# A change to a kernel

A Trainium2 kernel in Tile. Each change is traced through the code before it is run; then its result is given, and at the end why.

## The inputs

From the reference program:

~~~python
D_MODEL = 1024
BATCH = 1
SEQ = 512
DEPTH = 2
GRID_W = 64
N_MEM = 256
HEAD_DIM = 64
NA_HEADS = 6
NA_KH = 8
NA_KW = 16
DIL_PAIRS = ((128, 1), (512, 4), (2048, 16))
DIL_HEADS_PER_GROUP = 2
DIL_HEADS = 6
MEM_HEADS = 4
D_A = 384
D_B = 384
D_B_OUT = 128
D_M = 256
N_BRANCH = 3
D_IN = 3 * D_A + 3 * D_B + D_M + N_BRANCH * D_MODEL
D_FF = 2816
CONV_W = 3
Q_BLOCK = 128
RMS_EPS = 1e-6
NEG_INF = -1e30
kernel_name = 'hybrid_na_dilated_mem_encoder'
_drawn_inputs = setup_inputs
def setup_inputs(seed: int = 0) -> dict:
    key = jax.random.key(seed)
    ks = jax.random.split(key, 20)
    f32 = jnp.float32
    def nrm(k, shape, scale):
        return jax.random.normal(k, shape, f32) * scale
    def gain(k, shape):
        return 1.0 + 0.05 * jax.random.normal(k, shape, f32)
    return {
        'x': nrm(ks[0], (BATCH, SEQ, D_MODEL), 1.0),
        'mem': nrm(ks[1], (BATCH, N_MEM, D_MODEL), 1.0),
        'mem_norm_g': gain(ks[2], (D_MODEL,)),
        'g_pre_mix': gain(ks[3], (DEPTH, D_MODEL)),
        'w_in': nrm(ks[4], (DEPTH, D_MODEL, D_IN), D_MODEL ** -0.5),
        'rpb_na': nrm(ks[5], (DEPTH, NA_HEADS, 2 * NA_KH - 1, 2 * NA_KW - 1), 0.5),
        'w_mem_kv': nrm(ks[6], (DEPTH, D_MODEL, 2 * D_M), D_MODEL ** -0.5),
        'b_gate': nrm(ks[7], (DEPTH, N_BRANCH, D_MODEL), 0.1),
        'w_br_a': nrm(ks[8], (DEPTH, D_A, D_MODEL), D_A ** -0.5),
        'w_br_b': nrm(ks[9], (DEPTH, D_B_OUT, D_MODEL), D_B_OUT ** -0.5),
        'w_br_m': nrm(ks[10], (DEPTH, D_M, D_MODEL), D_M ** -0.5),
        'w_out': nrm(ks[11], (DEPTH, D_MODEL, D_MODEL), D_MODEL ** -0.5),
        'g_post_mix': gain(ks[12], (DEPTH, D_MODEL)),
        'g_pre_ffn': gain(ks[13], (DEPTH, D_MODEL)),
        'w_up': nrm(ks[14], (DEPTH, D_MODEL, 2 * D_FF), D_MODEL ** -0.5),
        'conv_w': nrm(ks[15], (DEPTH, CONV_W, 2 * D_FF), CONV_W ** -0.5),
        'conv_b': nrm(ks[16], (DEPTH, 2 * D_FF), 0.02),
        'w_down': nrm(ks[17], (DEPTH, D_FF, D_MODEL), D_FF ** -0.5),
        'g_post_ffn': gain(ks[18], (DEPTH, D_MODEL)),
    }
def setup_inputs(seed=0):
    import zlib
    import numpy as np
    out = dict(_drawn_inputs(seed))
    spreads = {}
    factors = {}
    for name, (base, spread) in spreads.items():
        noise = np.random.default_rng([zlib.crc32(name.encode()), seed]).standard_normal(out[name].shape)
        drawn = base * np.exp(spread * noise) if base else spread * noise
        out[name] = __import__('jax').numpy.asarray(drawn.astype(out[name].dtype))
    for name, factor in factors.items():
        out[name] = (out[name] * factor).astype(out[name].dtype)
    return out
~~~

## The kernel

This version passes the check below.

~~~python
import heapq
import concourse.bass as bass
import concourse.tile as tile
from concourse import mybir
from concourse._compat import with_exitstack
F32 = mybir.dt.float32
F32R = mybir.dt.float32r
AF = mybir.ActivationFunctionType
ALU = mybir.AluOpType
AX = mybir.AxisListType
D_MODEL = 1024
SEQ = 512
GRID_W = 64
N_MEM = 256
NA_HEADS = 6
MEM_HEADS = 4
D_FF = 2816
KD = D_MODEL // 128
NIN = 44
NFF = D_FF // 128
RMS_EPS = 1e-6
BIG = 1e30
HALVES = (slice(0, 256), slice(256, 512))
FULL = slice(0, 512)
FIRST = (0, 3, 6, 1, 4, 7)
ORDER = mybir.DependencyInfo(mybir.DependencyClass.NoSync, mybir.DependencyReason.DATA)
V_PRE, V_POST, V_PREF, V_POSTF, V_BG, V_CW, V_CB = 0, 8, 16, 24, 32, 56, 188
V_N = 232
LAT_QK, LAT_SM, LAT_T = 1.0, 4.5, 1.5
STEP_A, STEP_B, STEP_M = 9.0, 12.0, 8.0
class Woven:
    def __init__(self, tc):
        self.tc, self.nc = tc, tc.nc
        self.clk, self.seq = 0.0, 0
        self.jobs, self.waiting, self.flags = [], [], set()
        self.prev, self.busy = None, False
    def pe(self, inst, cost):
        ins = inst.ins
        if self.prev is not None:
            self.tc.add_manual_dep(ins, self.prev.name, ORDER, reason="issue order")
        self.prev = ins
        self.clk += cost
    def spawn(self, gen, delay=0.0):
        self.seq += 1
        heapq.heappush(self.jobs, (self.clk + delay, self.seq, gen))
    def _step(self):
        due, _, gen = heapq.heappop(self.jobs)
        self.clk = max(self.clk, due)
        self.busy = True
        got = next(gen, None)
        self.busy = False
        if got is None:
            return
        if isinstance(got, str):
            if got in self.flags:
                self.spawn(gen)
            else:
                self.waiting.append((got, gen))
        else:
            self.spawn(gen, got)
    def tick(self):
        while not self.busy and self.jobs and self.jobs[0][0] <= self.clk:
            self._step()
    def give(self, flag):
        self.flags.add(flag)
        for f, gen in [w for w in self.waiting if w[0] == flag]:
            self.spawn(gen)
        self.waiting = [w for w in self.waiting if w[0] != flag]
    def need(self, *flags):
        for f in flags:
            while f not in self.flags:
                self._step()
@with_exitstack
def tile_hybrid_encoder(ctx, tc, xT, memT, memg, vecs, rpb, w_in, w_kv, w_bra, w_brb, w_brm,
                        w_out, w_up, w_down, c_ident, c_mask, c_tab0, c_tab1, out):
    nc = tc.nc
    depth = w_in.shape[0]
    const = ctx.enter_context(tc.tile_pool(name="const", bufs=1))
    wp = ctx.enter_context(tc.tile_pool(name="wp", bufs=3))
    mp = ctx.enter_context(tc.tile_pool(name="mp", bufs=38))
    hp = ctx.enter_context(tc.tile_pool(name="hp", bufs=16))
    tp = ctx.enter_context(tc.tile_pool(name="tp", bufs=2))
    sp = ctx.enter_context(tc.tile_pool(name="sp", bufs=12))
    ps_mm = ctx.enter_context(tc.tile_pool(name="ps_mm", bufs=3, space=bass.MemoryType.PSUM))
    ps_s = ctx.enter_context(tc.tile_pool(name="ps_s", bufs=2, space=bass.MemoryType.PSUM))
    ps_t = ctx.enter_context(tc.tile_pool(name="ps_t", bufs=2, space=bass.MemoryType.PSUM))
    ps_o = ctx.enter_context(tc.tile_pool(name="ps_o", bufs=1, space=bass.MemoryType.PSUM))
    uid, last_copy = [0], [None]
    wv = Woven(tc)
    def nm(s):
        uid[0] += 1
        return f"{s}_{uid[0]}"
    def big(dt=F32R, shape=(128, 512)):
        return mp.tile(list(shape), dt, tag="m", name=nm("m"))
    def htile(dt=F32R, shape=(128, 512)):
        return hp.tile(list(shape), dt, tag="h", name=nm("h"))
    def ktile(dt=F32R, shape=(128, 512)):
        return tp.tile(list(shape), dt, tag="ka", name=nm("ka"), bufs=6)
    def ytile(shape=(128, 512)):
        return tp.tile(list(shape), F32, tag="y", name=nm("y"), bufs=8)
    def small(tag, bufs, shape=(128, 256)):
        return tp.tile(list(shape), F32, tag=tag, name=nm(tag), bufs=bufs)
    def smalls(n=2):
        return sp.tile([128, n], F32, tag="st", name=nm("st"))
    def mmbank(shape=(128, 512)):
        return ps_mm.tile(list(shape), F32, tag="mm", name=nm("mm"))
    def sbank(shape=(128, 512)):
        return ps_s.tile(list(shape), F32, tag="s", name=nm("s"))
    def tbank(shape=(128, 512)):
        return ps_t.tile(list(shape), F32, tag="pt", name=nm("pt"))
    def obank(p=64):
        return ps_o.tile([p, 512], F32, tag="o", name=nm("o"))
    def f32(ap):
        return ap.bitcast(F32)
    xs = [const.tile([128, 4, 512], F32, name=f"x{i}") for i in range(2)]
    x = [xs[k // 4][:, k % 4, :] for k in range(KD)]
    def load_x(half):
        for i in range(2):
            nc.sync.dma_start(out=xs[i][:, :, half], in_=xT[:, 4 * i:4 * i + 4, half])
    load_x(HALVES[0])
    ident = const.tile([128, 128], F32, name="ident")
    nc.scalar.dma_start(out=ident, in_=c_ident)
    vec = const.tile([128, depth, V_N], F32, name="vec")
    nc.scalar.dma_start(out=vec, in_=vecs)
    mg = const.tile([128, KD], F32, name="mg")
    nc.scalar.dma_start(out=mg, in_=memg)
    mean = const.tile([128, 1], F32, name="mean")
    nc.gpsimd.memset(mean, 1.0 / D_MODEL)
    ones = const.tile([128, 128], F32, name="ones")
    nc.gpsimd.memset(ones, 1.0)
    eps = const.tile([128, 1], F32, name="eps")
    nc.gpsimd.memset(eps, RMS_EPS)
    zero = const.tile([128, 8], F32, name="zero")
    nc.gpsimd.memset(zero, 0.0)
    mask = const.tile([128, 3, 256], F32, name="mask")
    nc.gpsimd.dma_start(out=mask, in_=c_mask)
    tab0 = const.tile([128, 2, 515], F32, name="tab0")
    nc.gpsimd.dma_start(out=tab0, in_=c_tab0)
    tab1 = const.tile([128, 2, 256], F32, name="tab1")
    nc.gpsimd.dma_start(out=tab1, in_=c_tab1)
    def split(src, hi, lo, eng=None):
        last_copy[0] = nc.scalar.copy(hi, src).ins
        (eng or nc.vector).tensor_sub(lo, src, f32(hi))
    def weights(src, K, C, slot=None, eng=None):
        raw = wp.tile([128, K, C], F32, tag="wraw", name=nm("wraw"))
        nc.sync.dma_start(out=raw, in_=src)
        if slot is None:
            hi = wp.tile([128, K, C], F32R, tag="whi", name=nm("whi"), bufs=2)
            lo = wp.tile([128, K, C], F32R, tag="wlo", name=nm("wlo"), bufs=2)
            split(raw, hi, lo, eng)
            return [(hi[:, k, :], lo[:, k, :]) for k in range(K)]
        n = 512 // C
        w = []
        for k in range(0, K, n):
            c = min(n, K - k)
            hi, lo = slot(F32R, (128, c, C)), slot(F32R, (128, c, C))
            split(raw[:, k:k + c, :], hi, lo, eng)
            w += [(hi[:, i, :], lo[:, i, :]) for i in range(c)]
        return w
    def mm(ps, a, b, first, last, cost):
        wv.pe(nc.tensor.matmul(ps, a, b, start=first, stop=last), cost)
    def mm3(ps, a, b, first, last, n=512):
        (ah, al), (bh, bl) = a, b
        cost = max(n, 256) / 2400.0
        mm(ps, ah, bh, first, False, cost)
        mm(ps, ah, bl, False, False, cost)
        mm(ps, al, bh, False, last, cost)
    def transposes(ps, srcs):
        for i, s in enumerate(srcs):
            wv.pe(nc.tensor.transpose(ps[:, 128 * i:128 * i + 128], s, ident), 0.11)
    def linear(ps, w, rhs, cols=FULL, c0=0, k0=0, total=None):
        n = len(w)
        total = total or n
        for k in range(n):
            mm3(ps, [t[:, c0:c0 + 128] for t in w[k]], [t[:, cols] for t in rhs[k0 + k]],
                k0 + k == 0, k0 + k == total - 1, cols.stop - cols.start)
            wv.tick()
    def transpose_split(srcs, slot=big):
        ps = tbank()
        transposes(ps, srcs)
        hi, lo = slot(), slot()
        split(ps, hi, lo)
        return hi, lo
    def sumsq_add(acc, src, first, slot=None):
        if first:
            nc.scalar.activation(acc, src, AF.Square)
        else:
            n = acc.shape[-1]
            sq = slot((128, 256)) if slot else small("sq2", 3) if n == 256 else small("sq", 1, (128, 512))
            nc.scalar.activation(sq, src, AF.Square)
            nc.vector.tensor_add(acc, acc, sq)
    def acctile():
        return small("acc", 2, (128, 512))
    def rstd_job(acc, n, box):
        nb = n // 128
        bank = tbank((128, n + nb))
        pr, pt = bank[:, 0:n], bank[:, n:n + nb]
        for b in range(nb):
            mm(pt[:, b:b + 1], acc[:, 128 * b:128 * b + 128], mean, True, True, 0.11)
        rs = smalls(nb)
        nc.scalar.activation(rs, pt, AF.Sqrt, bias=eps, scale=1.0)
        nc.vector.reciprocal(rs, rs)
        diag = small("h32", 4, (128, n))
        for b in range(nb):
            nc.vector.tensor_scalar_mul(diag[:, 128 * b:128 * b + 128], ident, rs[:, b:b + 1])
        yield 1.2
        mm(pr, ones, diag, True, True, n * 4 / 2400.0)
        box.append(pr)
    def normed(src, g, rs, hi, lo):
        h32 = small("h32", 4)
        nc.vector.scalar_tensor_tensor(out=h32, in0=src, scalar=g, in1=rs, op0=ALU.mult, op1=ALU.mult)
        split(h32, hi, lo)
    def pre_norm_job(l, goff, acc, hs, i):
        half, box = HALVES[i], []
        yield from rstd_job(acc[:, half], 256, box)
        for k in range(KD):
            normed(x[k][:, half], vec[:, l, goff + k:goff + k + 1], box[0], hs[k][0][:, half], hs[k][1][:, half])
        yield 1.2
        wv.give(f"h{l}.{goff}.{i}")
    def post_norm_tile(l, goff, m, ps, og, acc, cols):
        nc.scalar.activation(og[m][:, cols], ps, AF.Copy, scale=vec[:, l, goff + m:goff + m + 1])
        sumsq_add(acc[:, cols], ps, m == 0)
    def end_job(l, goff, og, acc, acc2, i, then):
        half, box = HALVES[i], []
        yield 1.4
        yield from rstd_job(acc[:, half], 256, box)
        for k in range(KD):
            nc.vector.tensor_mul(og[k][:, half], og[k][:, half], box[0])
            nc.vector.tensor_add(x[k][:, half], x[k][:, half], og[k][:, half])
            if acc2 is not None:
                sumsq_add(acc2[:, half], x[k][:, half], k == 0)
            else:
                nc.sync.dma_start(out=out[:, k, half], in_=x[k][:, half])
        if then is not None:
            yield 9.0
            yield from then(i)
    def h_tiles():
        return [(htile(), htile()) for _ in range(KD)]
    def mem_norm_job(l, hm, slot):
        raws = []
        for k2 in range(KD // 2):
            t = slot(F32, (128, 2, N_MEM))
            nc.scalar.dma_start(out=t, in_=memT[:, 2 * k2:2 * k2 + 2, :])
            raws += [t[:, 0, :], t[:, 1, :]]
        acc = small("h32", 4)
        for k in range(KD):
            sumsq_add(acc, raws[k], k == 0)
        yield 14.0
        box = []
        yield from rstd_job(acc, N_MEM, box)
        for k in range(KD):
            t = slot(F32R, (128, 2, N_MEM))
            normed(raws[k], mg[:, k:k + 1], box[0], t[:, 0, :], t[:, 1, :])
            hm.append((t[:, 0, :], t[:, 1, :]))
        yield 1.2
        wv.give(f"mem{l}")
    def mem_v_job(l, ps, vm):
        vT = small("h32", 4)
        nc.scalar.copy(vT, ps)
        yield 0.7
        pt = tbank((128, 2, 128))
        transposes(pt.rearrange("p a b -> p (a b)"), [vT[:, 128 * j:128 * j + 128] for j in range(2)])
        t = big(F32R, (128, 2, 2, 128))
        split(pt, t[:, 0], t[:, 1])
        vm.append(t)
        wv.give(f"vm{l}.{len(vm)}")
    def mem_kv(l, hm, km, vm):
        wv.need(f"mem{l}")
        for m in range(4):
            w = weights(w_kv[l, m], KD, 128)
            ps = mmbank((128, N_MEM))
            linear(ps, w, hm, slice(0, N_MEM))
            if m < 2:
                t = big(F32R, (128, 2, N_MEM))
                split(ps, t[:, 0, :], t[:, 1, :])
                km.append(t)
            else:
                wv.spawn(mem_v_job(l, ps, vm), 0.5)
    def group_weights(srcs, engs):
        return [weights(s, KD, 128, big, e) for s, e in zip(srcs, engs)]
    def group_banks():
        return [mmbank(), mmbank(), sbank(), sbank(), obank(128), tbank()]
    def run_group(grp, hs, half, flag):
        wv.need(flag)
        ws, pss = grp
        for i in range(0, len(ws), 2):
            for k in range(KD):
                rhs = [t[:, half] for t in hs[k]]
                for w, ps in zip(ws[i:i + 2], pss[i:i + 2]):
                    mm3(ps[:, half], w[k], rhs, k == 0, k == KD - 1, 256)
                wv.tick()
    def proj(l, m, hs):
        w = weights(w_in[l, m], KD, 128)
        ps = mmbank()
        linear(ps, w, hs)
        return ps
    def v_job(vT, vs, flag):
        yield 1.0
        vs.append(transpose_split([vT[:, 128 * j:128 * j + 128] for j in range(4)]))
        yield 1.5
        wv.give(flag)
    def softmax_rows(P, S, negmax):
        den = smalls(1)
        nc.scalar.activation(P, S, AF.Exp, bias=negmax, scale=-1.0, accum_out=den)
        nc.vector.reciprocal(den, den)
        nc.vector.tensor_scalar_mul(P, P, den)
    def a_block(ap):
        return ap.rearrange("p (i b c) -> p b i c", i=8, b=4)
    def a_q(ps, qkv):
        hi, lo = big(), big()
        v4 = lambda t: t.rearrange("p (b i c) -> p b i c", b=4, i=8)
        split(a_block(ps), v4(hi), v4(lo))
        qkv[0].append((hi, lo))
    def a_k(ps, qkv):
        kk = [ktile(F32R, (128, 528)) for _ in range(2)]
        for t in kk:
            nc.gpsimd.tensor_copy(t[:, 0:8], zero)
            nc.gpsimd.tensor_copy(t[:, 520:528], zero)
        nc.scalar.activation(kk[0][:, 8:520], ps, AF.Copy, scale=-0.125)
        nc.vector.scalar_tensor_tensor(out=kk[1][:, 8:520], in0=ps, scalar=-0.125, in1=f32(kk[0][:, 8:520]),
                                       op0=ALU.mult, op1=ALU.subtract)
        qkv[1].append(kk)
    def a_v(ps, qkv, flag):
        vT = small("vt", 1, (128, 512))
        ps3 = ps.rearrange("p (r c) -> p r c", r=8)
        vv = vT.rearrange("p (j r c) -> p j r c", j=4, r=8)
        nc.scalar.copy(vv[:, 1:4], ps3[:, :, 8:56].rearrange("p r (j c) -> p j r c", j=3))
        nc.vector.tensor_copy(vv[:, 0, :, 8:16], ps3[:, :, 0:8])
        nc.vector.tensor_copy(vv[:, 0, :, 0:8], ps3[:, :, 56:64])
        wv.spawn(v_job(vT, qkv[2], flag))
    def kwin(t, b):
        ap = t[:, 16 * b:16 * b + 480]
        return bass.AP(ap.tensor, ap.offset, [list(ap.ap[0]), [16, 2], [64, 8], [1, 16]])
    def a_bias(l, h):
        n01, n2r = ytile((128, 2, 256)), ytile((128, 2, 256))
        raw = n2r[:, 1, :]
        nc.gpsimd.dma_start(out=raw, in_=rpb[l, h])
        neg = (n01[:, 0, :], n01[:, 1, :], n01[:, 1, :], n2r[:, 0, :])
        for c, n in ((0, neg[0]), (1, neg[1]), (2, neg[3])):
            nc.gpsimd.tensor_sub(n, mask[:, c, :], raw)
        return neg
    def a_head_job(l, h, qkv, neg, oa):
        qs, ks, vs = qkv
        pr, row = h // 2, 64 * (h % 2)
        qh, ql = (t[row:row + 64, :] for t in qs[pr])
        kh, kl = (t[row:row + 64, :] for t in ks[pr])
        P = []
        for bp in range(2):
            s = sbank((128, 2, 256))
            for b2 in range(2):
                b = 2 * bp + b2
                qsl = slice(128 * b, 128 * b + 128)
                mm3(s[:, b2, :], (qh[:, qsl], ql[:, qsl]), (kwin(kh, b), kwin(kl, b)), True, True, 256)
            S = ytile((128, 2, 256))
            for b2 in range(2):
                b = 2 * bp + b2
                m = smalls(1)
                nc.vector.tensor_tensor_reduce(out=S[:, b2, :], in0=s[:, b2, :], in1=neg[b],
                                               op0=ALU.add, op1=ALU.min, accum_out=m, scale=1.0, scalar=3e38)
                softmax_rows(S[:, b2, :], S[:, b2, :], m)
                P.append(S[:, b2, :])
            yield LAT_QK if bp == 0 else LAT_SM
        vh, vl = vs[pr]
        c0, c1 = slice(0, 128), slice(128, 256)
        t0 = transpose_split([P[0][:, c0], P[3][:, c1], P[0][:, c1], P[1][:, c0]])
        yield 0.6
        t1 = transpose_split([P[1][:, c1], P[2][:, c0], P[2][:, c1], P[3][:, c0]])
        yield LAT_T
        po = obank()
        po2 = po.rearrange("p (b q) -> p b q", b=4)
        order = ((0, t0, 0, po2[:, 0:4:3, :]), (1, t0, 256, po[:, 0:256]),
                 (2, t1, 0, po[:, 128:384]), (3, t1, 256, po[:, 256:512]))
        order = (order[0], order[2], order[1], order[3])
        for j, t, off, dst in order:
            vsl = slice(128 * j + row, 128 * j + row + 64)
            rhs = [u[:, off:off + 256] for u in t]
            if j == 0:
                rhs = [u.rearrange("p (b q) -> p b q", b=2) for u in rhs]
            mm3(dst, (vh[:, vsl], vl[:, vsl]), rhs, j == 0, j == 3, 256)
        if h % 2 == 0:
            oa.append((big(), big()))
        dh, dl = oa[pr]
        src = po2.rearrange("p b (i c) -> p b i c", i=8)
        a, b_ = a_block(dh[row:row + 64, :]), a_block(dl[row:row + 64, :])
        nc.scalar.copy(a, src)
        nc.vector.tensor_sub(b_, src, f32(a))
        yield 1.5
        wv.give(f"oa{l}.{h}")
    def b_cls(ap):
        return ap.rearrange("p (j r) -> p r j", r=4)
    def r3(t):
        return t.rearrange("p (r j) -> p r j", r=4)
    def b_q(ps, qkv):
        hi, lo = big(), big()
        nc.scalar.activation(r3(hi), b_cls(ps), AF.Copy, scale=-0.125)
        nc.vector.scalar_tensor_tensor(out=r3(lo), in0=b_cls(ps), scalar=-0.125, in1=f32(r3(hi)),
                                       op0=ALU.mult, op1=ALU.subtract)
        qkv[0].append((hi, lo))
    def b_k(g, ps, qkv):
        hi, lo = big(), big()
        if g == 0:
            split(ps, hi, lo)
        else:
            split(b_cls(ps), r3(hi), r3(lo))
        qkv[1].append((hi, lo))
    def b_v(g, ps, qkv, flag):
        vT = small("vt", 1, (128, 512))
        if g == 0:
            nc.scalar.copy(vT, ps)
        else:
            nc.scalar.copy(r3(vT), b_cls(ps))
        wv.spawn(v_job(vT, qkv[2], flag))
    def b_job(l, sl, cp, qkv, po, ob):
        qs, ks, vs = qkv
        row = 64 * sl
        P, S1 = [], ytile((128, 2, 256))
        for c2 in range(2):
            r = 2 * cp + c2
            rsl = slice(128 * r, 128 * r + 128)
            S = ytile()
            s0 = sbank()
            mm3(s0, [t[row:row + 64, rsl] for t in qs[0]], [t[row:row + 64, :] for t in ks[0]], True, True)
            m0, m1 = smalls(1), smalls(1)
            nc.vector.tensor_tensor_reduce(out=S, in0=s0, in1=tab0[:, sl, 3 - r:515 - r],
                                           op0=ALU.add, op1=ALU.min, accum_out=m0, scale=1.0, scalar=3e38)
            s1 = sbank((128, 2, 128))
            for g in (1, 2):
                mm3(s1[:, g - 1, :], [t[row:row + 64, rsl] for t in qs[g]], [t[row:row + 64, rsl] for t in ks[g]],
                    True, True, 128)
            nc.vector.tensor_tensor_reduce(out=S1[:, c2, :], in0=s1.rearrange("p a b -> p (a b)"), in1=tab1[:, sl, :],
                                           op0=ALU.add, op1=ALU.min, accum_out=m1, scale=1.0, scalar=3e38)
            nc.vector.tensor_tensor(out=m0, in0=m0, in1=m1, op=ALU.min)
            d0, d1 = smalls(1), smalls(1)
            nc.scalar.activation(S, S, AF.Exp, bias=m0, scale=-1.0, accum_out=d0)
            nc.scalar.activation(S1[:, c2, :], S1[:, c2, :], AF.Exp, bias=m0, scale=-1.0, accum_out=d1)
            nc.vector.tensor_add(d0, d0, d1)
            nc.vector.reciprocal(d0, d0)
            nc.vector.tensor_scalar_mul(S, S, d0)
            nc.vector.tensor_scalar_mul(S1[:, c2, :], S1[:, c2, :], d0)
            P.append([S[:, 128 * i:128 * i + 128] for i in range(4)]
                     + [S1[:, c2, 128 * i:128 * i + 128] for i in range(2)])
            yield LAT_QK if c2 == 0 else LAT_SM
        tt = []
        for i in range(3):
            tt.append(transpose_split([P[c2][2 * i + a] for a in range(2) for c2 in range(2)]))
            yield 0.6 if i < 2 else LAT_T
        for kt in range(4):
            vsl = slice(128 * kt + row, 128 * kt + row + 64)
            off = 256 * (kt % 2)
            mm3(po[:, 256 * cp:256 * cp + 256], [t[:, vsl] for t in vs[0]], [t[:, off:off + 256] for t in tt[kt // 2]],
                kt == 0 and cp == 0, False, 256)
        for g in (1, 2):
            for c2 in range(2):
                r = 2 * cp + c2
                vsl = slice(128 * r + row, 128 * r + row + 64)
                off = 256 * (g - 1) + 128 * c2
                mm3(po[:, 128 * r:128 * r + 128], [t[:, vsl] for t in vs[g]], [t[:, off:off + 128] for t in tt[2]],
                    False, cp == 1 and g == 2 and c2 == 1, 128)
        if cp == 1:
            dh, dl = ob
            src = r3(po)
            a, b_ = b_cls(dh[row:row + 64, :]), b_cls(dl[row:row + 64, :])
            nc.scalar.copy(a, src)
            nc.vector.tensor_sub(b_, src, f32(a))
            yield 1.5
            wv.give(f"ob{l}.{sl}")
    def m_q(ps, qm):
        hi, lo = ktile(), ktile()
        nc.scalar.activation(hi, ps, AF.Copy, scale=-0.125)
        nc.vector.scalar_tensor_tensor(out=lo, in0=ps, scalar=-0.125, in1=f32(hi), op0=ALU.mult, op1=ALU.subtract)
        qm.append((hi, lo))
    def m_head_job(l, h, qm, km, vm, om):
        pr, row = h // 2, 64 * (h % 2)
        kk = [km[pr][row:row + 64, i, :] for i in range(2)]
        P = []
        for qp in range(2):
            s = sbank((128, 2, 256))
            for q2 in range(2):
                qsl = slice(128 * (2 * qp + q2), 128 * (2 * qp + q2) + 128)
                mm3(s[:, q2, :], [t[row:row + 64, qsl] for t in qm[pr]], kk, True, True, 256)
            m = smalls(2)
            nc.vector.tensor_reduce(out=m, in_=s, op=ALU.min, axis=AX.X)
            S = ytile((128, 2, 256))
            for q2 in range(2):
                softmax_rows(S[:, q2, :], s[:, q2, :], m[:, q2:q2 + 1])
                P.append(S[:, q2, :])
            yield LAT_QK if qp == 0 else LAT_SM
        tt = []
        for kt in range(2):
            tt.append(transpose_split([P[q][:, 128 * kt:128 * kt + 128] for q in range(4)]))
            yield 0.6 if kt == 0 else LAT_T
        po = obank()
        for kt in range(2):
            mm3(po, (vm[pr][:, 0, kt, row:row + 64], vm[pr][:, 1, kt, row:row + 64]), tt[kt], kt == 0, kt == 1)
        if h % 2 == 0:
            om.append((big(), big()))
        dh, dl = om[pr]
        split(po, dh[row:row + 64, :], dl[row:row + 64, :])
        yield 1.5
        wv.give(f"om{l}.{h}")
    def attention_job(l, qkva, qkvb, qm, km, vm, oa, ob, om):
        neg = a_bias(l, 0)
        for h in range(NA_HEADS):
            yield f"va{l}.{h // 2}"
            nxt = a_bias(l, h + 1) if h + 1 < NA_HEADS else None
            wv.spawn(a_head_job(l, h, qkva, neg, oa))
            neg = nxt
            yield STEP_A
        for g in range(3):
            yield f"vb{l}.{g}"
        yield f"oa{l}.5"
        ob.append((ktile(), ktile()))
        for sl in range(2):
            po = obank()
            for cp in range(2):
                wv.spawn(b_job(l, sl, cp, qkvb, po, ob[0]))
                yield STEP_B
            yield f"ob{l}.{sl}"
        yield f"qm{l}"
        for h in range(MEM_HEADS):
            wv.spawn(m_head_job(l, h, qm, km, vm, om))
            yield STEP_M
    def gated(l, br, m, hs, wbr, c0, ob, acc):
        psg = proj(l, 20 + 8 * br + m, hs)
        gs = ytile()
        c = V_BG + 8 * br + m
        nc.scalar.activation(gs, psg, AF.Sigmoid, bias=vec[:, l, c:c + 1], scale=1.0)
        psb = mmbank()
        linear(psb, wbr, ob, FULL, c0)
        if br == 0:
            nc.vector.tensor_mul(acc[m], psb, gs)
        else:
            nc.vector.tensor_mul(gs, psb, gs)
            nc.gpsimd.tensor_add(acc[m], acc[m], gs)
    def conv(l, m, ps):
        y = ytile()
        col = lambda o: vec[:, l, o + m:o + m + 1]
        nc.scalar.activation(y, ps, AF.Identity, bias=col(V_CB), scale=col(V_CW + 44))
        nc.vector.scalar_tensor_tensor(out=y[:, 1:512], in0=ps[:, 0:511], scalar=col(V_CW), in1=y[:, 1:512],
                                       op0=ALU.mult, op1=ALU.add)
        nc.vector.scalar_tensor_tensor(out=y[:, 0:511], in0=ps[:, 1:512], scalar=col(V_CW + 88), in1=y[:, 0:511],
                                       op0=ALU.mult, op1=ALU.add)
        return y
    def sublayer_end(l, goff, w_of, rhs, n_half, then):
        og = [ytile() for _ in range(KD)]
        acc = acctile()
        acc2 = acctile() if then is not None else None
        n0 = KD - n_half
        total = len(rhs)
        def one(m, ps, parts, cols):
            k0 = 0
            for w in parts:
                w = w()
                linear(ps, w, rhs, cols, 0, k0, total)
                k0 += len(w)
            post_norm_tile(l, goff, m, ps, og, acc, cols)
        for m in range(n0):
            one(m, mmbank(), w_of(m, None), FULL)
        ws = {m: [p() for p in w_of(m, m - n0)] for m in range(n0, KD)}
        for i, half in enumerate(HALVES):
            for m in (range(n0, KD) if i == 0 else range(KD - 1, n0 - 1, -1)):
                one(m, mmbank()[:, :256], [lambda w=w: w for w in ws[m]], half)
            wv.spawn(end_job(l, goff, og, acc, acc2, i, None if then is None else (lambda i: then(acc2, i))))
    V, G = nc.vector, nc.gpsimd
    acc2 = acctile()
    warm = smalls(1)
    nc.scalar.activation(warm, eps, AF.Sqrt)
    for k in range(KD):
        sumsq_add(acc2[:, HALVES[0]], x[k][:, HALVES[0]], k == 0, ytile)
    hs = h_tiles()
    wv.spawn(pre_norm_job(0, V_PRE, acc2, hs, 0))
    gw = group_weights([w_in[0, m] for m in FIRST[:2]], (V, G))
    load_x(HALVES[1])
    wv.need(f"h0.{V_PRE}.0")
    with tc.issue_after(last_copy[0]):
        for k in range(KD):
            sumsq_add(acc2[:, HALVES[1]], x[k][:, HALVES[1]], k == 0, ytile)
    wv.spawn(pre_norm_job(0, V_PRE, acc2, hs, 1), 4.0)
    gw += group_weights([w_in[0, m] for m in FIRST[2:]], (V, G, V, G))
    hm = []
    wv.spawn(mem_norm_job(0, hm, big), 6.0)
    km, vm = [], []
    for l in range(depth):
        pss = group_banks()
        for i in range(2):
            run_group((gw, pss), hs, HALVES[i], f"h{l}.{V_PRE}.{i}")
        if l == 0:
            mem_kv(l, hm, km, vm)
        qkva, qkvb, qm, oa, ob, om = ([], [], []), ([], [], []), [], [], [], []
        wv.spawn(attention_job(l, qkva, qkvb, qm, km, vm, oa, ob, om))
        for pr in range(3):
            for i, evac in enumerate((a_q, a_k, a_v)):
                ps = pss[3 * pr + i] if pr < 2 else proj(l, 3 * i + pr, hs)
                evac(ps, qkva, *([f"va{l}.{pr}"] if i == 2 else []))
        for g in range(3):
            if g > 0:
                wv.need(f"oa{l}.{2 * g - 1}")
            b_q(proj(l, 9 + g, hs), qkvb)
            b_k(g, proj(l, 12 + g, hs), qkvb)
            b_v(g, proj(l, 15 + g, hs), qkvb, f"vb{l}.{g}")
        wv.need(f"oa{l}.5")
        for i in range(2):
            m_q(proj(l, 18 + i, hs), qm)
        wv.give(f"qm{l}")
        acc = [None] * KD
        for m in range(KD):
            if m == 4:
                wv.need(f"ob{l}.1")
            acc[m] = big(F32)
            gated(l, 0, m, hs, weights(w_bra[l, m], 3, 128, big), 0, oa, acc)
        for m in range(KD):
            if m % 4 == 0:
                wb = weights(w_brb[l, m // 4], 1, 512, big)
            gated(l, 1, m, hs, wb, 128 * (m % 4), ob, acc)
        wv.need(*[f"om{l}.{h}" for h in range(MEM_HEADS)])
        ms = []
        for m in range(KD):
            if m % 2 == 0:
                wb = weights(w_brm[l, m // 2], 2, 256, big)
            gated(l, 2, m, hs, wb, 128 * (m % 2), om, acc)
            hi, lo = big(), big()
            split(acc[m], hi, lo)
            ms.append((hi, lo))
        up = (0, 22, 1, 23, 2, 24)
        hs = h_tiles()
        sublayer_end(l, V_POST, lambda m, i: [lambda: weights(w_out[l, m], KD, 128, big if i is not None and i >= 2 else None)],
                     ms, 6, lambda a, i, l=l, hs=hs: pre_norm_job(l, V_PREF, a, hs, i))
        gw = group_weights([w_up[l, m] for m in up], (G,) * 6)
        pss = group_banks()
        for i in range(2):
            run_group((gw, pss), hs, HALVES[i], f"h{l}.{V_PREF}.{i}")
        fs = []
        for j in range(NFF):
            ys = []
            for half in range(2):
                m = j + NFF * half
                if m in up:
                    ps = pss[up.index(m)]
                else:
                    w = weights(w_up[l, m], KD, 128)
                    ps = mmbank()
                    linear(ps, w, hs)
                ys.append(conv(l, m, ps))
            nc.scalar.activation(ys[0], ys[0], AF.Gelu_apprx_tanh)
            nc.vector.tensor_mul(ys[0], ys[0], ys[1])
            hi, lo = (big(), big()) if j < 19 else (ktile(), ktile())
            split(ys[0], hi, lo)
            fs.append((hi, lo))
        def w_of(m, i):
            return [lambda p0=p0, pn=pn: weights(w_down[l, m, :, p0:p0 + pn, :], pn, 128,
                                                 htile if i is not None and (i == 1 or p0 == 16) else None)
                    for p0, pn in ((0, 8), (8, 8), (16, 6))]
        if l == depth - 1:
            sublayer_end(l, V_POSTF, w_of, fs, 2, None)
            while wv.jobs:
                wv._step()
        else:
            hm, km, vm = [], [], []
            wv.spawn(mem_norm_job(l + 1, hm, htile))
            box = []
            def then(a, i, l=l, box=box):
                if i == 0:
                    box.extend(h_tiles())
                return pre_norm_job(l + 1, V_PRE, a, box, i)
            sublayer_end(l, V_POSTF, w_of, fs, 1, then)
            mem_kv(l + 1, hm, km, vm)
            gw = group_weights([w_in[l + 1, m] for m in FIRST], (G,) * 6)
            wv.need(f"h{l + 1}.{V_PRE}.0")
            hs = box
def _consts():
    import numpy as np
    f32 = np.float32
    ident = np.eye(128, dtype=f32)
    mask = np.empty((3, 128, 256), f32)
    for n, b in enumerate((0, 1, 3)):
        c = 16 * b + np.arange(16)
        kc = 16 * b - 8 + np.arange(32)
        start = np.clip(c - 8, 0, GRID_W - 16)[:, None]
        ok = (kc[None, :] >= start) & (kc[None, :] < start + 16)
        ok = np.broadcast_to(ok.reshape(1, 16, 2, 1, 16), (8, 16, 2, 8, 16)).reshape(128, 256)
        mask[n] = np.where(ok, 0.0, BIG)
    mask = np.ascontiguousarray(mask.transpose(1, 0, 2))
    slopes = (f32(2.0) ** (-f32(8.0) * np.arange(1, 7, dtype=f32) / f32(6.0))).astype(f32)
    j = np.arange(128)
    dj = j[:, None] - j[None, :]
    tab0 = np.empty((128, 2, 515), f32)
    tab1 = np.empty((128, 2, 2, 128), f32)
    for s in range(2):
        d = np.abs(np.arange(515)[None, :] - 3 - 4 * j[:, None])
        tab0[:, s] = np.where(d <= 64, slopes[s] * d.astype(f32), BIG)
        d = np.abs(4 * dj).astype(f32)
        tab1[:, s, 0] = np.where(np.abs(dj) <= 64, slopes[2 + s] * d, BIG)
        tab1[:, s, 1] = np.where(dj % 4 == 0, slopes[4 + s] * d, BIG)
    return {"c_ident": ident, "c_mask": mask,
            "c_tab0": tab0, "c_tab1": tab1.reshape(128, 2, 256)}
def _layout(inputs):
    import numpy as np
    g = {k: np.asarray(v) for k, v in inputs.items()}
    L = g["w_in"].shape[0]
    def tiles(w, c):
        d, n = w.shape[1:]
        return np.ascontiguousarray(w.reshape(L, d // 128, 128, n // c, c).transpose(0, 3, 2, 1, 4))
    def cols(v):
        return v.reshape(L, -1, 128)
    a = {}
    a["xT"] = np.ascontiguousarray(g["x"][0].T.reshape(KD, 128, SEQ).transpose(1, 0, 2))
    a["memT"] = np.ascontiguousarray(g["mem"][0].T.reshape(KD, 128, N_MEM).transpose(1, 0, 2))
    a["memg"] = np.ascontiguousarray(g["mem_norm_g"].reshape(KD, 128).T)
    vec = np.concatenate([cols(g["g_pre_mix"]), cols(g["g_post_mix"]), cols(g["g_pre_ffn"]), cols(g["g_post_ffn"]),
                          cols(g["b_gate"]), cols(g["conv_w"]), cols(g["conv_b"])], axis=1)
    a["vecs"] = np.ascontiguousarray(vec.transpose(2, 0, 1))
    pad = np.zeros((L, NA_HEADS, 15, 31 + 32), g["rpb_na"].dtype)
    pad[..., 16:47] = g["rpb_na"]
    i, cc, t, r, c = np.ogrid[:8, :16, :2, :8, :16]
    a["rpb"] = np.ascontiguousarray(pad[:, :, r - i + 7, 16 * t + c - 8 - cc + 31].reshape(L, NA_HEADS, 128, 256))
    a["w_in"] = tiles(g["w_in"], 128)
    a["w_kv"] = tiles(g["w_mem_kv"], 128)
    a["w_bra"] = tiles(g["w_br_a"], 128)
    a["w_brb"] = tiles(g["w_br_b"], 512)
    a["w_brm"] = tiles(g["w_br_m"], 256)
    a["w_out"] = tiles(g["w_out"], 128)
    a["w_up"] = tiles(g["w_up"], 128)
    a["w_down"] = tiles(g["w_down"], 128)
    a.update(_consts())
    return a
_INS = ["xT", "memT", "memg", "vecs", "rpb", "w_in", "w_kv", "w_bra", "w_brb", "w_brm", "w_out", "w_up", "w_down",
        "c_ident", "c_mask", "c_tab0", "c_tab1"]
def kernel(**inputs):
    import numpy as _np
    import concourse.bacc as _bacc
    import concourse.tile as _tile
    from concourse import mybir as _mybir
    from concourse.bass_utils import run_bass_kernel_spmd as _run
    nc = _bacc.Bacc("TRN2", target_bir_lowering=False, num_devices=1)
    laid = _layout(inputs)
    arrays, args = {}, []
    for name in _INS:
        a = laid[name]
        arrays[f"in_{name}_dram"] = a
        args.append(nc.dram_tensor(f"in_{name}_dram", a.shape, _mybir.dt.from_np(a.dtype), kind="ExternalInput").ap())
    args.append(nc.dram_tensor("out_0_dram", (128, KD, SEQ), F32, kind="ExternalOutput").ap())
    with _tile.TileContext(nc) as tc:
        tile_hybrid_encoder(tc, *args)
    r = _run(nc, [arrays], core_ids=[0])
    got = r.results[0]["out_0_dram"]
    return _np.ascontiguousarray(got.transpose(1, 0, 2).reshape(D_MODEL, SEQ).T)[None]
~~~

## The check

Each version is built for the chip and then run in the instruction-level simulator with its race detector on. The run must end, and the outputs must be finite and agree with the reference within bounds. A version can fail by a data race, a semaphore race, a deadlock, NaN or inf, wrong values, a read of memory that it has not written, or a refusal by the build. The simulator fills memory that was never written with NaN and refuses most reads of bytes that still belong to an earlier tile. Tile gives a tile its slot at its first write; tiles of one tag take their slots in the order in which the code first writes them, while other ready work may be reordered; a deadlock over slots is found when the kernel is built.

## Change 1, to the kernel above

~~~diff
--- before.py
+++ after.py
@@ -85,7 +85,7 @@
     ps_s = ctx.enter_context(tc.tile_pool(name="ps_s", bufs=2, space=bass.MemoryType.PSUM))
     ps_t = ctx.enter_context(tc.tile_pool(name="ps_t", bufs=2, space=bass.MemoryType.PSUM))
     ps_o = ctx.enter_context(tc.tile_pool(name="ps_o", bufs=1, space=bass.MemoryType.PSUM))
-    uid, last_copy = [0], [None]
+    uid, last_copy, last_act = [0], [None], [None]
     wv = Woven(tc)
     def nm(s):
         uid[0] += 1
@@ -186,7 +186,7 @@
             nc.scalar.activation(acc, src, AF.Square)
         else:
             n = acc.shape[-1]
-            sq = slot((128, 256)) if slot else small("sq2", 3) if n == 256 else small("sq", 1, (128, 512))
+            sq = slot((128, 256)) if slot else small("sq2", 4) if n == 256 else small("sq", 1, (128, 512))
             nc.scalar.activation(sq, src, AF.Square)
             nc.vector.tensor_add(acc, acc, sq)
     def acctile():
@@ -217,9 +217,9 @@
             normed(x[k][:, half], vec[:, l, goff + k:goff + k + 1], box[0], hs[k][0][:, half], hs[k][1][:, half])
         yield 1.2
         wv.give(f"h{l}.{goff}.{i}")
-    def post_norm_tile(l, goff, m, ps, og, acc, cols):
+    def post_norm_tile(l, goff, m, ps, og, acc, cols, first):
         nc.scalar.activation(og[m][:, cols], ps, AF.Copy, scale=vec[:, l, goff + m:goff + m + 1])
-        sumsq_add(acc[:, cols], ps, m == 0)
+        sumsq_add(acc[:, cols], ps, first)
     def end_job(l, goff, og, acc, acc2, i, then):
         half, box = HALVES[i], []
         yield 1.4
@@ -321,7 +321,7 @@
                                        op0=ALU.mult, op1=ALU.subtract)
         qkv[1].append(kk)
     def a_v(ps, qkv, flag):
-        vT = small("vt", 1, (128, 512))
+        vT = small("sq", 1, (128, 512))
         ps3 = ps.rearrange("p (r c) -> p r c", r=8)
         vv = vT.rearrange("p (j r c) -> p j r c", j=4, r=8)
         nc.scalar.copy(vv[:, 1:4], ps3[:, :, 8:56].rearrange("p r (j c) -> p j r c", j=3))
@@ -404,7 +404,7 @@
             split(b_cls(ps), r3(hi), r3(lo))
         qkv[1].append((hi, lo))
     def b_v(g, ps, qkv, flag):
-        vT = small("vt", 1, (128, 512))
+        vT = small("sq", 1, (128, 512))
         if g == 0:
             nc.scalar.copy(vT, ps)
         else:
@@ -524,7 +524,7 @@
         psg = proj(l, 20 + 8 * br + m, hs)
         gs = ytile()
         c = V_BG + 8 * br + m
-        nc.scalar.activation(gs, psg, AF.Sigmoid, bias=vec[:, l, c:c + 1], scale=1.0)
+        last_act[0] = nc.scalar.activation(gs, psg, AF.Sigmoid, bias=vec[:, l, c:c + 1], scale=1.0).ins
         psb = mmbank()
         linear(psb, wbr, ob, FULL, c0)
         if br == 0:
@@ -542,24 +542,26 @@
                                        op0=ALU.mult, op1=ALU.add)
         return y
     def sublayer_end(l, goff, w_of, rhs, n_half, then):
+        with tc.issue_after(last_act[0]):
+            nc.scalar.activation(smalls(1), eps, AF.Sqrt)
         og = [ytile() for _ in range(KD)]
         acc = acctile()
         acc2 = acctile() if then is not None else None
         n0 = KD - n_half
         total = len(rhs)
-        def one(m, ps, parts, cols):
+        def one(m, ps, parts, cols, first):
             k0 = 0
             for w in parts:
                 w = w()
                 linear(ps, w, rhs, cols, 0, k0, total)
                 k0 += len(w)
-            post_norm_tile(l, goff, m, ps, og, acc, cols)
+            post_norm_tile(l, goff, m, ps, og, acc, cols, first)
         for m in range(n0):
-            one(m, mmbank(), w_of(m, None), FULL)
+            one(m, mmbank(), w_of(m, None), FULL, m == 0)
         ws = {m: [p() for p in w_of(m, m - n0)] for m in range(n0, KD)}
         for i, half in enumerate(HALVES):
             for m in (range(n0, KD) if i == 0 else range(KD - 1, n0 - 1, -1)):
-                one(m, mmbank()[:, :256], [lambda w=w: w for w in ws[m]], half)
+                one(m, mmbank()[:, :256], [lambda w=w: w for w in ws[m]], half, m == (0, KD - 1)[i] and n0 == 0)
             wv.spawn(end_job(l, goff, og, acc, acc2, i, None if then is None else (lambda i: then(acc2, i))))
     V, G = nc.vector, nc.gpsimd
     acc2 = acctile()
@@ -623,8 +625,8 @@
             ms.append((hi, lo))
         up = (0, 22, 1, 23, 2, 24)
         hs = h_tiles()
-        sublayer_end(l, V_POST, lambda m, i: [lambda: weights(w_out[l, m], KD, 128, big if i is not None and i >= 2 else None)],
-                     ms, 6, lambda a, i, l=l, hs=hs: pre_norm_job(l, V_PREF, a, hs, i))
+        sublayer_end(l, V_POST, lambda m, i: [lambda: weights(w_out[l, m], KD, 128, (None, None, ktile, big)[min(i, 3)])],
+                     ms, 8, lambda a, i, l=l, hs=hs: pre_norm_job(l, V_PREF, a, hs, i))
         gw = group_weights([w_up[l, m] for m in up], (G,) * 6)
         pss = group_banks()
         for i in range(2):
@@ -641,7 +643,7 @@
                     ps = mmbank()
                     linear(ps, w, hs)
                 ys.append(conv(l, m, ps))
-            nc.scalar.activation(ys[0], ys[0], AF.Gelu_apprx_tanh)
+            last_act[0] = nc.scalar.activation(ys[0], ys[0], AF.Gelu_apprx_tanh).ins
             nc.vector.tensor_mul(ys[0], ys[0], ys[1])
             hi, lo = (big(), big()) if j < 19 else (ktile(), ktile())
             split(ys[0], hi, lo)
~~~

### Trace

1. Hunks in order.
- `last_act` is a new one-element list beside `last_copy`.
- `sumsq_add`: tag `sq2` goes from 3 to 4 slots of 1 KiB.
- `post_norm_tile` takes `first` instead of testing `m == 0`.
- `a_v` and `b_v`: `vT` moves from tag `vt` (removed) to `sq`, 1 slot, same shape (128, 512).
- `gated`: the Sigmoid's instruction is stored in `last_act[0]`.
- `sublayer_end`: a Sqrt of `eps` into a fresh `smalls(1)` under `tc.issue_after(last_act[0])`; `first` is passed through `one`.
- The `V_POST` call: `n_half` goes from 6 to 8, and weight slots are chosen by `(None, None, ktile, big)[min(i, 3)]`.
- FFN: the Gelu's instruction is stored in `last_act[0]`.

2. Names. `last_act[0] = ...` is an item assignment, so the nested functions write the outer list and create no local. Is it ever `None` when `issue_after` reads it? `sublayer_end` for `V_POST` runs after 24 `gated` calls, and for `V_POSTF` after 22 Gelu lines. Both store `.ins`, as the `last_copy` line does for a ScalarE instruction. It is always set.

3. The added Sqrt. It reads `eps`, memset at the start, and writes a [128,1] fp32 SBUF tile that nobody reads. The form equals `nc.scalar.activation(warm, eps, AF.Sqrt)`: legal engine, legal memory. The NoSync edge points from an earlier ScalarE instruction to a later one. Could the `st` tag (12 slots) jam? All `smalls` of the attention jobs have had their readers traced, since `wv.need` on every `om` flag comes before the `V_POST` call. The FFN makes none, and earlier norm jobs finish before `run_group`'s second flag. The slot comes free. ScalarE's neighbours are the last Sigmoid or Gelu and the following copies; none reads this tile.

4. `n_half = 8` gives `n0 = 8 - 8 = 0`. The loop `for m in range(n0)` is empty, so `w_of(m, None)` is never called for `V_POST` and `min(None, 3)` never arises. In `ws`, `i = m`: m=0 and m=1 take `None`, m=2 takes `ktile`, m=3..7 take `big`. `V_POSTF` has its own `w_of`, unchanged.

5. Initialisation of `acc`. Previously m=0 covered all 512 columns; now each half needs its own first writer. `m == (0, KD - 1)[i] and n0 == 0`: half 0 runs 0..7 and is first at m=0; half 1 runs 7..0 and is first at m=7. Middle trip, half 1, m=4: false, so it squares into `sq2` and adds. Last trip, m=0 in half 1: false, where the old `m == 0` test would have reset the sum. For `V_POSTF`, n0 is 7 (layer 0) or 6 (layer 1): m=0 in the FULL loop is first; at m=7 in half 1 the `n0 == 0` term gives false. Both sums contain eight terms exactly once. No NaN is read, since `end_job` for half i takes only `acc[:, half]`.

6. `og` tiles. `og[m][:, cols]` is written by halves, and `end_job` reads `og[k][:, half]` for the half already traced for all eight m. The y tag has 8 slots and `og` takes all. Earlier holders (attention `S`, `gs`) have all readers traced. Later ones (`conv`) come after `run_group` needs `h{l}.16.1`, which `end_job(1)` precedes in the same generator. No claim overtakes a remaining reader.

7. The two `None` weights. `whi` and `wlo` have 2 slots; m=0 and m=1 hold both until the end of half 1, where reverse order reads them last. Does anything claim a third meanwhile? m=2..7 use other tags, the next `gw` uses `big`, and no job calls `weights`. The next is `w_up` at j=3, after all of it. `wraw` is freed by each split.

8. `ktile` for m=2. K=8, C=128, so n=4 and there are two chunks, hi and lo each: 4 tiles of (128, 4, 128) F32R, 2048 bytes per partition, against the tag's largest (128, 528), 2112 bytes. The tag has 6 slots. Who still holds them? `qm` has 4, last read by the `m_head_job` matmuls, all traced before `om{l}.3`; `ob` has 2, last read in the br=1 `linear`. All six are releasable by earlier instructions. The next claimants are the six tiles of j=19..21, after half 1 has read m=2. No demand of 7 remains.

9. `big` for m=3..7: 5 × 4 = 20 tiles, plus 16 in `ms`, makes 36 of 38. Does a 37th, 38th and 39th exist? The eight `acc[m]` are last read by `split(acc[m], hi, lo)`; `oa`, `om`, `km`, `vm` and the branch weights are last read by matmuls traced earlier. So 36 are held, and it fits with 2 spare. Then `group_weights` wants 24: two fit, the rest wait for half-1 matmuls. Those matmuls need only `ws`, `ms`, and `mm` banks emptied by copies traced before `gw`. The manual PE chain puts group matmuls later, so the wait points backwards in the code only.

10. PE chain and `pt` banks. Half 1 now costs 8 × 8 × 3 × 256/2400 ≈ 20.5 on `clk`. `end_job(0)` is due at 1.4, its broadcast at 2.6, the `then` part at 11.6, the second broadcast at 12.8 and the flag at 14.0. So it is traced inside half 1, and its bank is read and free before `group_banks` starts. `end_job(1)` runs during the first group pair. Its `pre_norm_job` falls at about 11.6 into the group, when `pss[5]` holds one `pt` bank (third pair, from 10.2); the second bank serves it. Two of two: no third holder. The chain holds nothing that needs a later PE instruction.

11. `sq` shared by `vT` and the 512-wide squares. Could a square sit between a `vT` write and its transposes? With n0=0, `V_POST` no longer makes 512-wide squares, as its columns are 256; only `V_POSTF` does. By then every `v_job` is traced, since attention waits on each `va` and `vb` flag. Going the other way, layer 1's first `vT` follows squares whose `tensor_add` was traced earlier. Among themselves the six `vT` tiles rotate through one slot in the same sequence as under `vt`: the write for pr=1 waits for the pr=0 transposes, which enter the PE chain in pr=2's `proj` and rely only on the earlier `vT` and a `pt` bank. Every one of the 512 columns is written (192 = 3 × 64 handled as 1:4, plus block 0 in two parts). Not a cycle.

12. `sq2`: the extra slot costs 1 KiB and removing `vt` returns 2 KiB, so space shrinks. The squares' only reader is the next line's add.

13. PSUM accumulation. `linear` gives start at `k0 + k == 0` and stop at k=7, with a fresh `mm` bank per (m, half), so no two groups share one.

14. Weighing: nothing found is certain or probable to fail. The riskiest new access is half 1's first write of `acc` at m=7, closed by `m == (0, KD - 1)[i] and n0 == 0`; next is the 36-of-38 hold on the m tag, closed by the 20 + 16 count. The remaining doubt is slot scheduling under the tighter m tag. The forecast is that the version passes.

Verdict before the run: it passes the check (chance of passing: 88 in 100).

### Result

The version passed the check.

## Why change 1 passed

A near version read memory that it had not written, or went out of bounds:

~~~text
RuntimeError: Attempt to read data for sbuf tensor acc_793_3715 (id: 647) accessed memory that's uninitialized
~~~

From that version to this one:

~~~diff
--- before.py
+++ after.py
@@ -218,7 +218,7 @@
         yield 1.2
         wv.give(f"h{l}.{goff}.{i}")
-    def post_norm_tile(l, goff, m, ps, og, acc, cols):
+    def post_norm_tile(l, goff, m, ps, og, acc, cols, first):
         nc.scalar.activation(og[m][:, cols], ps, AF.Copy, scale=vec[:, l, goff + m:goff + m + 1])
-        sumsq_add(acc[:, cols], ps, m == 0)
+        sumsq_add(acc[:, cols], ps, first)
     def end_job(l, goff, og, acc, acc2, i, then):
         half, box = HALVES[i], []
@@ -550,5 +550,5 @@
         n0 = KD - n_half
         total = len(rhs)
-        def one(m, ps, parts, cols):
+        def one(m, ps, parts, cols, first):
             k0 = 0
             for w in parts:
@@ -556,11 +556,11 @@
                 linear(ps, w, rhs, cols, 0, k0, total)
                 k0 += len(w)
-            post_norm_tile(l, goff, m, ps, og, acc, cols)
+            post_norm_tile(l, goff, m, ps, og, acc, cols, first)
         for m in range(n0):
-            one(m, mmbank(), w_of(m, None), FULL)
+            one(m, mmbank(), w_of(m, None), FULL, m == 0)
         ws = {m: [p() for p in w_of(m, m - n0)] for m in range(n0, KD)}
         for i, half in enumerate(HALVES):
             for m in (range(n0, KD) if i == 0 else range(KD - 1, n0 - 1, -1)):
-                one(m, mmbank()[:, :256], [lambda w=w: w for w in ws[m]], half)
+                one(m, mmbank()[:, :256], [lambda w=w: w for w in ws[m]], half, m == (0, KD - 1)[i] and n0 == 0)
             wv.spawn(end_job(l, goff, og, acc, acc2, i, None if then is None else (lambda i: then(acc2, i))))
     V, G = nc.vector, nc.gpsimd
~~~

The change sets `n_half` to 8 for the `V_POST` call, so `n0` is 0. The full-width loop, whose m=0 pass used to overwrite all 512 columns of `acc`, no longer runs. Each half must now start its own sum. Half 0 visits m=0..7, but half 1 visits m=7..0, so its first square is at m=7.

The line that keeps this right is `one(m, mmbank()[:, :256], [lambda w=w: w for w in ws[m]], half, m == (0, KD - 1)[i] and n0 == 0)`. It makes m=0 overwrite in half 0 and m=7 in half 1. In the two `V_POSTF` calls (`n0` 7 and 6) the last term stays false, and `m == 0` in the full loop starts both halves.

The near version still had `sumsq_add(acc[:, cols], ps, m == 0)`. In half 1, m=7 then reached `nc.vector.tensor_add(acc, acc, sq)` on columns 256 to 511, which nothing had written. That fits the message naming `acc_793_3715` as uninitialized; the message gives no instruction, so the exact pair is likely. At m=0 the old test would also have overwritten seven summed terms (not run).

The deciding rule comes from the check's text and the message: a version can fail by a read of memory that it has not written, and here the read of `acc` in SBUF was refused. `HALVES`, `range(KD - 1, n0 - 1, -1)` and `sumsq_add` supply the rest.

On a chip. No chip run of this version is shown, and a pass in the simulator leaves that open.

The trace in hindsight. Step 5 decided it: it found the reversed order in half 1 and the m=7 overwrite, and noted that the old test would have reset the sum at m=0. The near run bears out the unwritten read at m=7 and leaves the reset untested.

Step 11 has a false number: "192 = 3 × 64 handled as 1:4". The slice `vv[:, 1:4]` covers 3 blocks of 8 × 16 = 128 columns, so 384; block 0 adds 2 × 64 = 128, making 512. Its conclusion of full coverage stands.

The pass settles the doubt over slots: 36 of 38 on tag `m`, 4 of 6 on `ka`, and the single `sq` slot shared with `vT`.

To carry over. When a change removes the full-width pass that initialised an accumulator, find the first iteration in each remaining loop order, reversed ones included, and check that exactly that iteration overwrites.
